# A change to a kernel

A Trainium2 kernel in raw Bass. Each change is traced through the code before it is run; then its result is given, and at the end why.

## The inputs

From the reference program:

~~~python
D_MODEL = 1024
BATCH = 1
SEQ = 256
DEPTH = 2
N_A = DEPTH // 2
N_B = DEPTH - N_A
HEAD_DIM = 64
MIX_WIDTH = D_MODEL
MEM_HEADS = 4
MEM_WIDTH = MEM_HEADS * HEAD_DIM
MEM_LEN = 256
CONV_CH = MIX_WIDTH - MEM_WIDTH
CONV_K = 3
NSA_HEADS = CONV_CH // HEAD_DIM
NSA_KV_GROUPS = 2
NSA_HPG = NSA_HEADS // NSA_KV_GROUPS
N_BRANCH = 3
NSA_Q_WIDTH = NSA_HEADS * HEAD_DIM
NSA_GATE_WIDTH = NSA_HEADS * N_BRANCH
CMP_LEN = 32
CMP_STRIDE = 16
CMP_HIDDEN = 256
SEL_BLOCK = 64
SEL_TOPK = 16
N_LOCAL_SEL = 2
WINDOW = 512
Q_BLOCK = 128
REL_BUCKETS = 32
REL_MAX_DIST = 1024
FF_DIM = 4 * D_MODEL
EPS = 1e-6
NEG = -1e30
FORCE_SCORE = 1e4
DEPTH_2 = 1
CHUNK = 64
NORM_EPS = 1e-6
RWKV_HEAD = 64
RWKV_WIDTH = D_MODEL
RWKV_HEADS = RWKV_WIDTH // RWKV_HEAD
DECAY_LORA = 64
AAA_LORA = 64
GATE_LORA = 128
RWKV_GN_EPS = 64e-5
RWKV_SPLITS = (RWKV_WIDTH, 2 * RWKV_WIDTH, 3 * RWKV_WIDTH, 3 * RWKV_WIDTH + DECAY_LORA, 3 * RWKV_WIDTH + DECAY_LORA + AAA_LORA)
SSD_WIDTH = 2 * D_MODEL
def setup_inputs(seed=0):
    out = dict(first_inputs(seed))
    for name, value in second_inputs(seed + 1).items():
        if name != "x":
            out[name + "_2"] = value
    return out
def setup_inputs(seed=0):
    import zlib
    import numpy as np
    out = dict(_drawn_inputs(seed))
    spreads = {}
    factors = {'b_q_gain': 5.214,
     'k_gain': 3.906,
     'mem_norm': 4.303,
     'mem_q_gain': 8.0,
     'mem_k_gain': 4.683,
     'b_gate_2': 3.558,
     'rwkv_w_decay_2': 4.713,
     'rwkv_k_k_2': 8.729,
     'rwkv_ln_g_2': 5.847,
     'rwkv_ln_b_2': 8.0,
     'ssd_norm_g_2': 3.428,
     'b_router_group_2': 38.469,
     'b_router_expert_2': 42.945,
     'cmp_pos': 2.811,
     'rwkv_r_k_2': 4.353,
     'ffn_norm_g_2': 4.361}
    for name, (base, spread) in spreads.items():
        noise = np.random.default_rng([zlib.crc32(name.encode()), seed]).standard_normal(out[name].shape)
        drawn = base * np.exp(spread * noise) if base else spread * noise
        out[name] = jnp.asarray(drawn.astype(out[name].dtype))
    for name, factor in factors.items():
        out[name] = (out[name] * factor).astype(out[name].dtype)
    return out
~~~

## The kernel

This version passes the check below. Parts that the changes do not touch are left out, as marked.

~~~python
from contextlib import ExitStack, contextmanager
import numpy as np
import concourse.bass as bass
from concourse import mybir
F32 = mybir.dt.float32
F32R = mybir.dt.float32r
BF16 = mybir.dt.bfloat16
I32 = mybir.dt.int32
ALU = mybir.AluOpType
ACT = mybir.ActivationFunctionType
AX = mybir.AxisListType
P = 128
S = 256
NT = S // P
D = 1024
KD = D // P
# ... lines 17 to 29 left out
NC = S // CMP_S - 1
# ... lines 31 to 33 left out
RC = RW // P
LORA = 64
CT = 64
CH = S // CT
R_COLS = 3 * RW + 2 * LORA + P
SW = 2048
SH = SW // HD
SG = 4
# ... lines 42 to 45 left out
NE, NG, EPG, DE = 32, 4, 8, 512
RING = 4
SLOTS = 64
FAR = 1024.0
UC = 512
# ... lines 51 to 57 left out
    parts = {}
# ... lines 59 to 88 left out
class Chain:
    def __init__(self, eng, sem):
        self.eng, self.sem, self.n = eng, sem, 0
# ... lines 92 to 95 left out
def three(pe, dst, left, right, start, stop):
    inside = not (start or stop)
# ... lines 98 to 103 stand in the diff
        self.turned, self.led, self.left = turned, led, left
    def tensor(self, pe, x_ready=None):
        if x_ready is not None:
            pe.wait_ge(x_ready, NT)
        for c in range(KD // 2):
            for t in range(NT):
                mm = pe.transpose(self.bank(c)[:, t * P:(t + 1) * P], self.x(t, c), self.ident)
            mm.then_inc(self.turned, 1)
    def scalar(self, act):
        for c in range(KD // 2):
            act.wait_ge(self.turned, c + 1)
            act.activation(self.part[:, c, 0:S], self.bank(c), ACT.Copy, scale=self.gain(c)).then_inc(self.led, 1)
    def vector(self, dve):
        for c in range(KD // 2):
            dve.wait_ge(self.led, c + 1)
            dve.scalar_tensor_tensor(self.part[:, c, S:], self.bank(c), self.gain(c),
                                     self.part[:, c, 0:S].bitcast(F32), ALU.mult, ALU.subtract).then_inc(self.left, 1)
class Stream:
    def __init__(self, slots, sems):
        self.slots, self.sems = slots, sems
        self.src = []
        self.need = {}
        self.done = {}
        self.issued = 0
    def count(self):
        loads = [0] * RING
        for n, src in enumerate(self.src):
# ... lines 131 to 133 left out
    def view(self, n):
        _, kc, cols = self.src[n]
        return self.slots[:, n % RING, 0:kc * cols].rearrange("p (k c) -> p k c", k=kc)
# ... lines 137 to 140 left out
        src, kc, cols = self.src[n]
        before = [u for u in range(n - RING, -1, -RING) if self.src[u] is not None][:1]
        assert not before or before[0] < end
        if before and before[0] in self.done:
            sp.wait_ge(*self.done[before[0]])
        dst = self.view(n) if len(src.shape) == 3 else self.slots[:, n % RING, 0:kc * cols]
        sp.dma_start(dst, src).then_inc(self.sems[n % RING], 16)
    def prefetch(self, sp, end, ahead=0):
# ... lines 149 to 152 left out
def program(nc, a, out, at, dumps=()):
    with ExitStack() as ctx:
        seen = {}
        def sb(name, shape, dt=F32, on=None, side=None):
            seen[name] = seen.get(name, 0) + 1
            name = name if seen[name] == 1 else f"{name}_{seen[name]}"
            return (on or ctx).enter_context(nc.sbuf_tensor(name, shape, dt, side=side) if side
                                              else nc.sbuf_tensor(name, shape, dt))
        used, cooling = [], []
        def sem(name):
            used.append(nc.alloc_semaphore(name=f"{name}_{len(seen)}_{len(used)}"))
            return used[-1]
# ... lines 165 to 173 left out
        def meeting():
            with nc.Block() as block:
                yield block
            end_stage()
        ps = ctx.enter_context(nc.psum_tensor("ps", [P, 8, 512], F32))
# ... lines 179 to 182 left out
        hT = sb("hT", [P, KD, S])
        sb("right_edge", [P, 24], side="right")
        def c_(name):
            lo, hi = at[name]
            return const[:, lo:hi]
        ident = c_("ident")
# ... lines 189 to 194 left out
                    def _(sp):
                        sp.dma_start(dd, t[tuple(slice(None) for _ in t.shape)]).then_inc(ds, 16)
                        sp.wait_ge(ds, 16)
        stream = Stream(slots, [ctx.enter_context(nc.semaphore(f"weights_landed_{s}")) for s in range(RING)])
        unit = {}
# ... lines 200 to 207 left out
        def columns(w, c0, c1, rows=D):
# ... lines 209 to 246 left out
        def keep_warm(pe, n, bank=7):
            nought = c_("noughts").bitcast(BF16)
            for _ in range(n):
                pe.matmul(ps[:, bank], nought[:, 0:P], nought[:, 0:UC], start=True, stop=True)
        def stage(name, n_jobs, produce, consume, on_vector=lambda j: j % 2 == 0, uses=(), loads=(), ahead=0):
# ... lines 252 to 257 left out
            with meeting() as block:
# ... lines 259 to 268 left out
                def _(dve):
                    chain = Chain(dve, chain_v)
                    for j in range(n_jobs):
                        if on_vector(j):
                            dve.wait_ge(full, j + 1)
                            consume(dve, j, bank(j), chain, True).then_inc(free_v, 1)
                @block.scalar
                def _(act):
                    chain = Chain(act, chain_a)
                    for j in range(n_jobs):
                        if not on_vector(j):
                            act.wait_ge(full, j + 1)
                            consume(act, j, bank(j), chain, False).then_inc(free_a, 1)
                @block.sync
                def _(sp):
                    for dst, src in loads:
                        sp.dma_start(dst, src).then_inc(loaded, 16)
                    if uses:
                        stream.prefetch(sp, max(dict(uses)) + 1, ahead)
# ... lines 288 to 294 stand in the diff
            followed, next_hi = sem(name + "_followed"), sem(name + "_next_hi")
            half_chunks = KD // 2
# ... lines 297 to 303 left out
            for _, _, products in units:
# ... lines 305 to 310 left out
                whole[1].append((full, n_full) if done else (used, n_used))
            with ExitStack() as on:
                own = pair is None
# ... lines 314 to 336 stand in the diff
                    for n in range(len(units)):
# ... lines 338 to 355 stand in the diff
                        def _(pool):
# ... lines 357 to 373 stand in the diff
                                    for k in range(step.start, step.stop):
                                        c = first_chunk + half * half_chunks + k
# ... lines 376 to 396 left out
                    def _(act):
                        chain = Chain(act, chain_a)
                        def split_w(n, s):
# ... lines 400 to 404 left out
                            act.activation(w[0][:, s, :], raw[:, s, :], ACT.Copy).then_inc(w_hi, 1)
                        def split_h(g, s):
                            c = slice(groups[g] + s.start, groups[g] + s.stop)
                            act.activation(pair[0][:, c, :], src[:, c, :], ACT.Copy).then_inc(h_hi, 1)
                        def empty(j):
# ... lines 410 to 412 left out
                            if act_then:
# ... lines 414 to 430 stand in the diff
                        def split_h(g, s):
                            dve.wait_ge(h_hi, after(g, s))
                            c = slice(groups[g] + s.start, groups[g] + s.stop)
                            dve.tensor_tensor(pair[1][:, c, :], src[:, c, :], pair[0][:, c, :].bitcast(F32),
                                              ALU.subtract).then_inc(h_lo, 1)
# ... lines 436 to 439 left out
                        def later(j):
# ... lines 441 to 458 stand in the diff
        def feature_products(u0, n_chunks):
            products = [(j, "feature", (j % 4) * P, P, None, True, True) for j in range(n_chunks)]
            return [(u0 + j // 4, 0, products[j:j + 4]) for j in range(0, n_chunks, 4)]
        def token_products(u0, n_units, width=UC):
# ... lines 463 to 466 left out
        def feature_chunk(pe, u, c0, width, dst, src=None):
# ... lines 468 to 471 left out
        def token_tile(pe, u, c0, width, t, dst, src=None, first=True, last=True):
# ... lines 473 to 487 left out
        cols = sb("cols", [P, 3, P])
# ... lines 489 to 510 left out
        for name, _, n in gain_rows:
# ... lines 512 to 518 left out
        first = ctx.enter_context(ExitStack())
# ... lines 520 to 527 left out
        def opening(mem, rows, table, hb, kn, kv, sq, st):
# ... lines 529 to 545 left out
            with meeting() as block:
# ... lines 547 to 683 left out
                def _(pe):
# ... lines 685 to 727 left out
                    for pair in range(MW // P):
                        pe.wait_ge((xT_v, xT_a)[pair], 1)
                        for t in range(NT):
# ... lines 731 to 744 stand in the diff
                    @block.scalar
# ... lines 746 to 751 stand in the diff
                            if in_parts or c % 2:
                                act.wait_ge(turned, c + 1)
                            for gname, g0, (hi, lo) in in_parts:
                                act.activation(hi[:, c, :], ps[:, c, 0:S], ACT.Copy, scale=col(gname, g0 + c))\
                                    .then_inc(led, 1)
# ... lines 757 to 760 left out
                    def _(dve):
# ... lines 762 to 764 left out
                        for h in range(2):
# ... lines 766 to 771 stand in the diff
                                for gname, g0, dst in plain:
                                    dve.tensor_scalar(dst[:, c, :], ps[:, c, 0:S], col(gname, g0 + c), None, ALU.mult)
                            for n, (gname, g0, (hi, lo)) in enumerate(in_parts):
                                dve.wait_ge(led, c * len(in_parts) + n + 1)
# ... lines 776 to 788 left out
                    def _(pool):
                        pool.wait_ge(squares, NT)
                        pool.tensor_scalar(stat[:, 0, :], stat[:, 0, :], EPS, None, ALU.add).then_inc(squares, 1)
                        pool.wait_ge(squares, NT + 1)
                        pool.tensor_tensor(stat[:, 1, :], stat[:, 0, :], c_("minus_half")[:, 0:NT], ALU.pow)\
                            .then_inc(rooted, 1)
                    @block.sync
                    def _(sp):
                        if sync:
                            sync(sp)
# ... lines 799 to 802 left out
                def _(pe):
                    keep_warm(pe, warm)
                @block.scalar
                def _(act):
                    for dst, src, sq, st, g, k in items:
                        act.activation(sq, src, ACT.Square, scale=HD ** -0.5 / k).then_inc(sums, 1)
                    for n, (dst, src, sq, st, g, k) in enumerate(items):
                        act.wait_ge(means, 2 * n + 2)
                        act.activation(st[:, 1], st[:, 0], ACT.Sqrt).then_inc(roots, 1)
# ... lines 812 to 834 left out
        def attention(name, items, cat, cT=None):
# ... lines 836 to 846 left out
            with ExitStack() as on:
# ... lines 848 to 867 left out
                with meeting() as block:
# ... lines 869 to 990 left out
                    def _(act):
# ... lines 992 to 1019 left out
                        def empty(i):
                            it = items[i]
                            for o, c0, c1 in it["empty"]:
                                act.wait_ge(given, given_after[i + 1])
# ... lines 1024 to 1026 left out
                        for i in range(n + 2):
                            if i < n:
                                exps(i)
                            if 1 <= i <= n:
# ... lines 1031 to 1054 stand in the diff
                    mm = pe.transpose(bank[:, t * P:(t + 1) * P], src[:, t, j * P:(j + 1) * P], ident)
                return mm
# ... lines 1057 to 1063 left out
        def turn_into_pair(name, src, chunks, pair, scale=None):
            turned, led, left = sem(name + "_turned"), sem(name + "_hi"), sem(name + "_lo")
# ... lines 1066 to 1075 left out
                def _(act):
                    for c in range(chunks):
                        act.wait_ge(turned, c + 1)
                        act.activation(pair[0][:, c, :], ps[:, c % 8, 0:S], ACT.Copy, scale=scale(c) if scale else 1.0)\
                            .then_inc(led, 1)
                @block.vector
                def _(dve):
                    for c in range(chunks):
                        dve.wait_ge(led, c + 1)
                        dve.scalar_tensor_tensor(pair[1][:, c, :], ps[:, c % 8, 0:S], scale(c) if scale else 1.0,
                                                 pair[0][:, c, :].bitcast(F32), ALU.mult, ALU.subtract)\
                            .then_inc(left, 1)
# ... lines 1088 to 1262 left out
        def conv_layer(kn, first):
            with ExitStack() as on:
# ... lines 1265 to 1318 left out
                def turn(pe, j, bank):
                    of, pair = divmod(j, MW // P)
                    for t in range(NT):
                        src = (qn[:, t], kn[:, 1, t])[of]
                        mm = pe.transpose(bank[:, t * P:(t + 1) * P], src[:, pair * P:(pair + 1) * P], ident)
                    return mm
                stage("mem_turns", 2 * MW // P, turn, lambda eng, j, bank, chain, vector:
                      copy(eng, vector, (qT[:, j] if j < 2 else mem_kT[:, 1, j - 2]), bank[:, 0:S]))
                inner.close()
# ... lines 1328 to 1334 stand in the diff
                sq = sb("mq_sq", [P, NT, MW], on=on)
# ... lines 1336 to 1393 left out
                    def _(pe):
                        keep_warm(pe, 10)
# ... lines 1396 to 1417 left out
                def turn(pe, j, bank):
                    for k in range(2):
                        mm = pe.transpose(bank[:, k * P:k * P + G * NC], hidden[:, j, k * P:(k + 1) * P],
                                          ident[0:G * NC, 0:G * NC])
                    return mm
# ... lines 1423 to 1602 left out
        def nsa_layer(sh, first, keys, held):
            with ExitStack() as on:
# ... lines 1605 to 1628 left out
                for t in range(NT):
# ... lines 1630 to 1632 left out
                    for k0 in range(0, NH // 2, pairs):
# ... lines 1634 to 1648 left out
                        items.append(dict(
# ... lines 1650 to 1656 left out
                            empty=[(0, 0, 4)] * (done == 4) + [(1, 0, 4)] * (done == NH // 2)))
                attention("nsa", items, cat, cT)
# ... lines 1659 to 1666 stand in the diff
                r = sb("rw_r", [P, RC, S], on=on)
# ... lines 1668 to 1670 left out
                with ExitStack() as on2:
                    shifted = sb("rw_shifted", [P, 2, S + 1], on=on2)
                    raw = lambda j: (r, k, v, lora)[j // RC][:, j % RC, :]
                    def consume(eng, j, bank, chain, vector):
# ... lines 1675 to 1678 left out
                        chain(eng.tensor_tensor(raw(j), bank[:, 0:S], sh[:, 1:], ALU.subtract))
                        return eng.tensor_tensor(raw(j), raw(j), sh[:, 0:S], ALU.add)
# ... lines 1681 to 1687 stand in the diff
                    bh = sb("rw_b", [P, RC, S], on=on2)
                    kh = sb("rw_k", [P, RC, S], on=on2)
# ... lines 1690 to 1695 left out
                    with ExitStack() as on3:
                        rwkv_chunks(on3, flat(v), flat(r), flat(k), gate, bonus, qr, bh, kh, flat(kk), carry)
# ... lines 1698 to 1727 stand in the diff
            tmp = sb("rw_tmp", [P, RC, S], on=on)
            sums = sb("rw_sums", [P, RC * CH, CT], on=on)
# ... lines 1730 to 1990 left out
                def _(pe):
                    for n, (g, p, s) in enumerate(order):
                        if s >= 0:
                            pe.wait_ge(taken, n - 1)
                            products(pe, g, p, s).then_inc(made, 1)
# ... lines 1996 to 2132 left out
        def ssd(keep):
            HG = SH // SG
            GW = SW // SG
            with ExitStack() as on:
# ... lines 2137 to 2140 left out
                with ExitStack() as on2:
# ... lines 2142 to 2161 left out
                    with meeting() as block:
                        @block.tensor
                        def _(pe):
# ... lines 2165 to 2195 left out
                            for i, src in enumerate((z_, u_)):
                                for t in range(NT):
                                    lo = (i * NT + t) * SH
# ... lines 2199 to 2205 stand in the diff
                                if n < 2:
                                    act.wait_ge(stream.sems[u0 % RING], stream.need[u0])
                                else:
                                    act.wait_ge(stream.sems[(u0 + n // 2) % RING], stream.need[u0 + n // 2])
                                    act.wait_ge(full, 2 * (n - 1))
                                raw, w = piece(n)
                                act.activation(w[0][:, s, :], raw[:, s, :], ACT.Copy).then_inc(w_hi, 1)
# ... lines 2213 to 2250 left out
                        def _(dve):
                            dve.wait_ge(dt_full, 1)
                            dve.tensor_scalar(z_, ps[0:SH, 7, 0:S], ssd_cols[:, 0:1], None, ALU.add).then_inc(dt_in, 1)
                            def split_w(n, s):
                                dve.wait_ge(w_hi, n + 2 if s.stop == KD else 1)
                                raw, w = piece(n)
                                dve.tensor_tensor(w[1][:, s, :], raw[:, s, :], w[0][:, s, :].bitcast(F32), ALU.subtract)\
                                    .then_inc(w_lo, 1)
# ... lines 2259 to 2265 left out
                            def other_taps(j):
                                dve.wait_ge(raw_out, j + 1)
                                d = part(j)
                                for tap in (2, 1, 0):
                                    back = 3 - tap
                                    last = dve.scalar_tensor_tensor(d[:, back:], raws[:, j % n_raw, 0:S - back],
# ... lines 2272 to 2339 left out
                with meeting() as block:
# ... lines 2341 to 2351 left out
                    def _(pe):
# ... lines 2353 to 2393 left out
                                    turn_y(g - 2, hg - 1)
# ... lines 2395 to 2400 stand in the diff
                            act.wait_ge(z_made, NT * g + t + 1)
# ... lines 2402 to 2440 left out
                    def _(pool):
                        for g in range(SG):
                            pool.wait_ge(means, g + 1)
                            pool.tensor_tensor(st[:, 1, g], st[:, 0, g], c_("minus_half")[:, 0:NT], ALU.pow)\
                                .then_inc(roots, 1)
                    @block.vector
                    def _(dve):
# ... lines 2448 to 2470 left out
                        def inputs(g):
                            if g >= 2:
                                dve.wait_ge(given, (g - 1) * HG)
                            for t in range(NT):
                                last = dve.tensor_tensor(per_head(xdt[:, g % 2, t, :]),
# ... lines 2476 to 2497 left out
                        def take_lo(g, half):
                            dve.wait_ge(y_hi, 2 * g + half + 1)
                            for c in range(2):
                                j = n_gc * g + 2 * half + c
                                last = dve.scalar_tensor_tensor(y_pair[1][:, j, :], y_bank(g, half)[:, c * S:(c + 1) * S],
# ... lines 2503 to 2528 left out
                        take_lo(SG - 2, 1)
                        scale(SG - 1)
# ... lines 2531 to 2546 stand in the diff
                    branch, half = divmod(j // NT, 2)
# ... lines 2548 to 2550 left out
                    if branch:
                        dve.tensor_tensor(part(by_a), part(by_a), src, ALU.add)
                split_stage("gate", token_products(ug, 4), lambda eng, j, bank, chain, vector:
# ... lines 2554 to 2564 stand in the diff
            landed = sem("router_landed")
            def load(sp):
                for lo, w in ((0, a["w_router_group_2"][0]), (NG, a["w_router_expert_2"][0])):
                    n = w.shape[1]
                    sp.dma_start(wr[:, :, lo:lo + n], w.rearrange("(k p) c -> p k c", p=P)).then_inc(landed, 16)
# ... lines 2570 to 2572 left out
        def router(flag, scaled, h_tok, rank, wr, gate_parts, eye, rows, stored):
            with ExitStack() as on:
# ... lines 2575 to 2598 left out
                with meeting() as block:
# ... lines 2600 to 2638 left out
                    def _(dve):
# ... lines 2640 to 2717 left out
                        dve.tensor_copy(rows[:, :], ps[0:NE, 3, 0:S]).then_inc(taken, 1)
                        dve.wait_ge(turned, 2)
                        dve.tensor_copy(flag[:, :], ps[0:1, 0, S:S + 1])
                    @block.sync
# ... lines 2722 to 2728 stand in the diff
            def load(sp):
                for s in range(MORE):
                    src, kc, _ = stream.src[unit["moe"] + RING + s]
# ... lines 2732 to 2770 left out
                def view(n):
                    return slot(n).rearrange("p (k c) -> p k c", k=4 if n % 3 == 2 else KD)
# ... lines 2773 to 3105 left out
        ahead = ctx.enter_context(ExitStack())
# ... lines 3107 to 3127 left out
        ahead.close()
# ... lines 3129 to 3136 stand in the diff
                    by_b = sb("by_b", [P, NT, D], on=on2)
                    bias = sb("gate_bias", [P, 2 * D], on=on2)
# ... lines 3139 to 3173 left out
         "w_exp_up_2 w_exp_down_2 final_norm_g_2").split()
# ... lines 3175 to 3181 stand in the diff
    for n in ("w_exp_gate_2", "w_exp_up_2", "w_exp_down_2"):
        w = arrays["in_" + n][0]
        rows, cols = w.shape[1:]
# ... lines 3185 to 3192 left out
~~~

## The check

Each version is built for the chip and then run in the instruction-level simulator with its race detector on. The run must end, and the outputs must be finite and agree with the reference within bounds. A version can fail by a data race, a semaphore race, a deadlock, NaN or inf, wrong values, a read of memory that it has not written, or a refusal by the build. The simulator fills memory that was never written with NaN and refuses most reads of bytes that still belong to an earlier tile.

## Change 1, to the kernel above

~~~diff
--- before.py
+++ after.py
@@ -98,6 +98,39 @@
     pe.matmul(dst, left[0], right[0], start=start, stop=False, skip_group_check=inside)
     pe.matmul(dst, left[0], right[1], start=False, stop=False, skip_group_check=inside)
     return pe.matmul(dst, left[1], right[0], start=False, stop=stop, skip_group_check=inside)
+class Ahead:
+    def __init__(self, stream, u, ring, pieces, in_ring=True):
+        self.stream, self.u, self.ring, self.pieces, self.in_ring = stream, u, ring, pieces, in_ring
+    def raw(self, j):
+        half = self.stream.src[self.u][1] // 2
+        return self.stream.view(self.u)[:, j * half:(j + 1) * half, :]
+    def part(self, p, j):
+        _, kc, cols = self.stream.src[self.u]
+        return self.ring[p][:, j, 0:kc // 2 * cols].rearrange("p (k c) -> p k c", c=cols)
+    def scalar(self, act, led):
+        act.wait_ge(self.stream.sems[self.u % RING], self.stream.need[self.u])
+        for j in range(self.pieces):
+            act.activation(self.part(0, j), self.raw(j), ACT.Copy).then_inc(led, 1)
+    def vector(self, dve, led):
+        for j in range(self.pieces):
+            dve.wait_ge(led, j + 1)
+            dve.tensor_tensor(self.part(1, j), self.raw(j), self.part(0, j).bitcast(F32), ALU.subtract)
+class TurnedIn:
+    def __init__(self, count, produce, bank, part, rounds, need, turned, led, left):
+        self.count, self.produce, self.bank, self.part = count, produce, bank, part
+        self.rounds, self.need, self.turned, self.led, self.left = rounds, need, turned, led, left
+    def tensor(self, pe):
+        for g in range(self.count):
+            self.produce(pe, g).then_inc(self.turned, 1)
+    def scalar(self, act, r):
+        for g in range(*self.rounds[r]):
+            act.wait_ge(self.turned, g + 1)
+            act.activation(self.part(0, g), self.bank(g), ACT.Copy).then_inc(self.led, 1)
+    def vector(self, dve, r):
+        for g in range(*self.rounds[r]):
+            dve.wait_ge(self.led, g + 1)
+            dve.tensor_tensor(self.part(1, g), self.bank(g), self.part(0, g).bitcast(F32), ALU.subtract)\
+                .then_inc(self.left, 1)
 class Turning:
     def __init__(self, x, bank, ident, part, gain, turned, led, left):
         self.x, self.bank, self.ident, self.part, self.gain = x, bank, ident, part, gain
@@ -288,7 +321,8 @@
                     if loads:
                         sp.wait_ge(loaded, 16 * len(loads))
         def split_stage(name, units, consume, src, pair=None, depth=3, on_vector=lambda j: j % 2 == 0, loads=(),
-                        act_then=None, dve_then=None, on_pool=None, early=None, ahead=0, warm_after=0, turning=None):
+                        act_then=None, dve_then=None, on_pool=None, early=None, ahead=0, warm_after=0, turning=None, given=None,
+                        turned_in=None):
             full, used, free_v, free_a = (sem(f"{name}_{s}") for s in ("full", "used", "free_v", "free_a"))
             w_hi, w_lo, h_hi, h_lo = (sem(f"{name}_{s}") for s in ("w_hi", "w_lo", "h_hi", "h_lo"))
             chain_v, chain_a, loaded = sem(name + "_chain_v"), sem(name + "_chain_a"), sem(name + "_loaded")
@@ -314,23 +348,33 @@
                 if own:
                     pair = [sb(f"{name}_h_{part}", [P, len(groups) * half_chunks, S], F32R, on=on)
                             for part in ("hi", "lo")]
-                w_split = [sb(f"{name}_w_{part}", [P, depth, half_chunks * UC], F32R, on=on) for part in ("hi", "lo")]
+                w_split = given.ring if given and given.in_ring else \
+                    [sb(f"{name}_w_{part}", [P, depth, half_chunks * UC], F32R, on=on) for part in ("hi", "lo")]
+                n_given = given.pieces if given else 0
+                assert not given or given.u == units[0][0]
                 def piece(n):
                     u = units[n // 2][0]
                     raw = stream.view(u)[:, (n % 2) * half_chunks:(n % 2 + 1) * half_chunks, :]
                     cols = stream.src[u][2]
+                    if n < n_given and not given.in_ring:
+                        return raw, [given.part(p, n) for p in range(2)]
                     return raw, [p[:, n % depth, 0:half_chunks * cols].rearrange("p (k c) -> p k c", c=cols)
                                  for p in w_split]
                 def steps(n):
                     return [slice(0, 1), slice(1, 2), slice(2, half_chunks)] if n == 0 else [slice(0, half_chunks)]
                 def after(n, s):
                     return n + 3 if s.stop == half_chunks else s.stop
-                def programme(split_w, split_h, empty, later=None, split_next=None, turn=None):
+                def w_after(n, s):
+                    return n + 1 - n_given if n_given else after(n, s)
+                def programme(split_w, split_h, empty, later=None, split_next=None, turn=None, turn_in=None):
                     for n in range(min(depth, n_pieces)):
-                        for s in steps(n):
+                        for i, s in enumerate(steps(n)):
                             if own and n < len(groups):
                                 split_h(n, s)
-                            split_w(n, s)
+                            if n >= n_given:
+                                split_w(n, s)
+                            if turn_in and n == 0:
+                                turn_in(i)
                     if own:
                         for g in range(depth, len(groups)):
                             split_h(g, slice(0, half_chunks))
@@ -338,18 +382,18 @@
                         for p in (2 * n + depth, 2 * n + 1 + depth):
                             if p < n_pieces:
                                 split_w(p, slice(0, half_chunks))
-                        if early and n == len(units) - 1:
+                        at_end = n == len(units) - 1
+                        if later and n:
+                            for j in whole[0][n - 1]:
+                                later(j)
+                        if early and at_end:
                             split_next()
-                        if turn and n == len(units) - 1:
+                        if turn and at_end:
                             turn()
                         for j in whole[0][n]:
                             empty(j)
-                        if later:
-                            for j in whole[0][n - 1] if n else ():
+                            if later and at_end:
                                 later(j)
-                    if later:
-                        for j in whole[0][-1]:
-                            later(j)
                 with meeting() as block:
                     if on_pool:
                         @block.gpsimd
@@ -357,17 +401,22 @@
                             on_pool(pool, free_v, nth)
                     @block.tensor
                     def _(pe):
-                        keep_warm(pe, 8)
+                        keep_warm(pe, 2 if turned_in else 8 if not given else 5 if own else 2)
+                        if turned_in:
+                            turned_in.tensor(pe)
                         for n, (u, first_chunk, products) in enumerate(units):
                             for half in range(2):
                                 _, w = piece(2 * n + half)
                                 for step, (job, kind, c0, width, t, first, last) in \
                                         [(s, p) for s in steps(2 * n + half) for p in products]:
                                     if job == products[0][0]:
-                                        pe.wait_ge(w_lo, after(2 * n + half, step))
+                                        if 2 * n + half >= n_given:
+                                            pe.wait_ge(w_lo, w_after(2 * n + half, step))
                                         if own:
                                             g = groups.index(first_chunk + half * half_chunks)
                                             pe.wait_ge(h_lo, after(g, step))
+                                    if turned_in and 2 * n + half < 2 and turned_in.need(2 * n + half, step, t):
+                                        pe.wait_ge(turned_in.left, turned_in.need(2 * n + half, step, t))
                                     if half == 0 and first and job >= n_banks:
                                         b = job - n_banks
                                         pe.wait_ge(free_v if on_vector(b) else free_a, nth(b))
@@ -414,17 +463,15 @@
                                 act.wait_ge(free_v, nth(j))
                                 act_then(act, j).then_inc(followed, 1)
                         def split_next():
-                            w, raw, u = early
-                            act.wait_ge(stream.sems[u % RING], stream.need[u])
-                            for j in range(2):
-                                act.activation(w[0][:, j], raw(j), ACT.Copy).then_inc(next_hi, 1)
+                            early.scalar(act, next_hi)
                         programme(split_w, split_h, empty, split_next=split_next,
-                                  turn=turning and (lambda: turning.scalar(act)))
+                                  turn=turning and (lambda: turning.scalar(act)),
+                                  turn_in=turned_in and (lambda r: turned_in.scalar(act, r)))
                     @block.vector
                     def _(dve):
                         chain = Chain(dve, chain_v)
                         def split_w(n, s):
-                            dve.wait_ge(w_hi, after(n, s))
+                            dve.wait_ge(w_hi, w_after(n, s))
                             raw, w = piece(n)
                             dve.tensor_tensor(w[1][:, s, :], raw[:, s, :], w[0][:, s, :].bitcast(F32), ALU.subtract)\
                                 .then_inc(w_lo, 1)
@@ -441,18 +488,16 @@
                             dve.wait_ge(followed, j + 1)
                             dve_then(dve, j, chain)
                         def split_next():
-                            w, raw, u = early
-                            for j in range(2):
-                                dve.wait_ge(next_hi, j + 1)
-                                dve.tensor_tensor(w[1][:, j], raw(j), w[0][:, j].bitcast(F32), ALU.subtract)
+                            early.vector(dve, next_hi)
                         programme(split_w, split_h, empty, later if dve_then else None, split_next,
-                                  turning and (lambda: turning.vector(dve)))
+                                  turning and (lambda: turning.vector(dve)),
+                                  turned_in and (lambda r: turned_in.vector(dve, r)))
                     @block.sync
                     def _(sp):
                         for dst, source in loads:
                             sp.dma_start(dst, source).then_inc(loaded, 16)
                         for n, (u, _, _) in enumerate(units):
-                            stream.done[u] = (w_lo, 2 * (n + 1) + 2)
+                            stream.done[u] = (w_lo, 2 * (n + 1) + (2 if not n_given else -n_given))
                         stream.prefetch(sp, units[-1][0] + 1, ahead)
                         if loads:
                             sp.wait_ge(loaded, 16 * len(loads))
@@ -731,14 +776,14 @@
                             mm = pe.transpose(ps[:, 4 + pair, t * P:(t + 1) * P], kn[:, 0, t, pair * P:(pair + 1) * P],
                                               ident)
                         mm.then_inc(k_turned, 1)
-        def norm(name, src, outs, scaled=None, sync=None):
+        def norm(name, src, outs, scaled=None, sync=None, early=None):
             with ExitStack() as on:
                 if scaled is None:
                     scaled = sb(name + "_scaled", [P, NT, D], on=on)
                 stat = sb(name + "_stat", [P, 2, NT], on=on)
                 squares, rooted, scaled_v, scaled_a = \
                     (sem(name + s) for s in ("_squares", "_rooted", "_scaled_v", "_scaled_a"))
-                turned, led = sem(name + "_turned"), sem(name + "_led")
+                turned, led, next_hi = (sem(name + s) for s in ("_turned", "_led", "_next_hi"))
                 in_parts = [o for o in outs if isinstance(o[2], list)]
                 plain = [o for o in outs if not isinstance(o[2], list)]
                 with meeting() as block:
@@ -746,6 +791,8 @@
                     def _(act):
                         act.activation(scaled[:, 0, :], src[:, 0, :], ACT.Square, scale=D ** -0.5,
                                        accum_out=stat[:, 0, 0:1]).then_inc(squares, 1)
+                        if early:
+                            early.scalar(act, next_hi)
                         act.wait_ge(rooted, 1)
                         act.activation(scaled[:, 1, :], src[:, 1, :], ACT.Copy, scale=stat[:, 1, 1:2]).then_inc(scaled_a, 1)
                         for c in range(KD):
@@ -766,6 +813,8 @@
                             half = slice(h * UC, (h + 1) * UC)
                             dve.tensor_scalar(scaled[:, 0, half], src[:, 0, half], stat[:, 1, 0:1], None, ALU.mult)\
                                 .then_inc(scaled_v, 1)
+                        if early:
+                            early.vector(dve, next_hi)
                         for c in range(KD):
                             if c % 2 == 0:
                                 dve.wait_ge(turned, c + 1)
@@ -1031,24 +1080,28 @@
                                 take(i - 1)
                             if i >= 2:
                                 empty(i - 2)
+        def ahead_of(name, u, on, depth, side=None, in_ring=True):
+            return Ahead(stream, u, [sb(f"{name}_w{'' if in_ring else '0'}_{s}", [P, depth, KD // 2 * UC], F32R, on=on,
+                                        side=side) for s in ("hi", "lo")], 1, in_ring)
         def mlp_first(layer, on):
             u = unit[f"mlp{layer}"]
-            w = [sb(f"mlp{layer}_w0_" + s, [P, 2, KD // 2, UC], F32R, on=on, side="right") for s in ("hi", "lo")]
+            w = [sb(f"mlp{layer}_w0_" + s, [P, 2, KD // 2 * UC], F32R, on=on, side="right") for s in ("hi", "lo")]
             h_near = sb(f"mlp{layer}_h_near", [P, KD // 2, 2 * S], F32R, on=on, side="right")
-            return (w, lambda j: stream.view(u)[:, j * KD // 2:(j + 1) * KD // 2, :], u), h_near
+            return Ahead(stream, u, w, 2), h_near
         def half_turning(name, layer, half, part, bank):
             turned, led, left = (sem(f"{name}_{s}") for s in ("turned", "led", "left"))
             c0 = half * KD // 2
             return Turning(lambda t, c: x[:, t, (c0 + c) * P:(c0 + c + 1) * P], bank, ident, part,
                            lambda c: col("mlp_norm", layer * KD + c0 + c), turned, led, left)
-        def add_projection(name, u0, src, early=None, layer=None, h_near=None):
+        def add_projection(name, u0, src, early=None, layer=None, h_near=None, given=None, pair=None,
+                           turned_in=None):
             def consume(eng, j, bank, chain, vector):
                 half, t = divmod(j, NT)
                 dst = x[:, t, half * UC:(half + 1) * UC]
                 return eng.tensor_tensor(dst, dst, bank, ALU.add)
             turning = h_near is not None and half_turning(name, layer, 0, h_near, lambda c: ps[:, 4 + c, 0:S])
             split_stage(name, token_products(u0, 2), consume, src, on_vector=lambda j: True, depth=2, early=early,
-                        turning=turning)
+                        turning=turning, given=given, pair=pair, turned_in=turned_in)
         def turn_into(name, src, chunks, dst, dst0=0, scale=None):
             def produce(pe, j, bank):
                 for t in range(NT):
@@ -1328,7 +1381,7 @@
                 attention("mem_attn0", [memory_item(0, t, qT, nconv, [(1, 2, 4)]) for t in range(NT)], cat)
                 early, h_near = mlp_first(0, first)
                 add_projection("out0", unit["out0"], cat, early, 0, h_near)
-                return early[0], h_near
+                return [w[:, :, :].rearrange("p j (k c) -> p j k c", c=UC) for w in early.ring], h_near
         def memory_queries(layer, q, qT):
             with ExitStack() as on:
                 qn = sb("mq_n", [P, NT, MW], on=on)
@@ -1659,8 +1712,8 @@
                 inner.close()
                 early, h_near = mlp_first(1, first)
                 add_projection("out1", unit["out1"], cat, early, 1, h_near)
-                return early[0], h_near
-        def rwkv(by_a):
+                return [w[:, :, :].rearrange("p j (k c) -> p j k c", c=UC) for w in early.ring], h_near
+        def rwkv(by_a, first, held):
             with ExitStack() as on:
                 lora = sb("rw_lora", [P, 2, S], on=on)
                 v = sb("rw_v", [P, RC, S], on=on)
@@ -1681,7 +1734,8 @@
                     n_ch = R_COLS // P
                     split_stage("rwkv_in", feature_products(u0, n_ch), consume, hT, on_vector=lambda j: True,
                                 loads=[(w_da[0:LORA, :], a["rwkv_w_decay_2"][0]), (w_da[LORA:P, :], a["rwkv_w_a_2"][0]),
-                                       (w_g, a["rwkv_w_g_2"][0])])
+                                       (w_g, a["rwkv_w_g_2"][0])], given=first)
+                held.close()
                 flat = lambda z: z[:, :, :].rearrange("p c s -> p (c s)")
                 with ExitStack() as on2:
                     qr = sb("rw_qr", [P, RC * CH, 2 * CT], on=on2)
@@ -1698,30 +1752,19 @@
                 pair = [sb("yaT_" + part, [P, RC, S], F32R, on=on) for part in ("hi", "lo")]
                 rows = lambda t: slice(t * HD, (t + 1) * HD)
                 y_of = flat(k).rearrange("p (n c f) -> p n c f", n=CH, c=RC)
-                turned, led = sem("ya_turned"), sem("ya_led")
-                with meeting() as block:
-                    @block.tensor
-                    def _(pe):
-                        for n in range(CH):
-                            for c in range(RC):
-                                for hp in range(2):
-                                    mm = pe.matmul(ps[rows(hp), n, c * CT:(c + 1) * CT], y_of[rows(hp), n, c, :],
-                                                   c_("ident64")[rows(hp), :], start=True, stop=True)
-                            mm.then_inc(turned, 1)
-                    @block.scalar
-                    def _(act):
-                        for n in range(CH):
-                            act.wait_ge(turned, n + 1)
-                            act.activation(pair[0][:, :, n * CT:(n + 1) * CT],
-                                           ps[:, n].rearrange("p (c s) -> p c s", c=RC), ACT.Copy).then_inc(led, 1)
-                    @block.vector
-                    def _(dve):
-                        for n in range(CH):
-                            dve.wait_ge(led, n + 1)
-                            part = slice(n * CT, (n + 1) * CT)
-                            dve.tensor_tensor(pair[1][:, :, part], ps[:, n].rearrange("p (c s) -> p c s", c=RC),
-                                              pair[0][:, :, part].bitcast(F32), ALU.subtract)
-                project("up_rwkv", unit["up_rwkv"], None, by_a, pair=pair)
+                turned, led, left = (sem("ya_" + s) for s in ("turned", "led", "left"))
+                def turn(pe, n):
+                    for c in range(RC):
+                        for hp in range(2):
+                            mm = pe.matmul(ps[rows(hp), n, c * CT:(c + 1) * CT], y_of[rows(hp), n, c, :],
+                                           c_("ident64")[rows(hp), :], start=True, stop=True)
+                    return mm
+                turned_in = TurnedIn(CH, turn, lambda n: ps[:, n].rearrange("p (c s) -> p c s", c=RC),
+                                     lambda p, n: pair[p][:, :, n * CT:(n + 1) * CT],
+                                     [(0, 2), (2, CH), (CH, CH)],
+                                     lambda piece, step, t: CH // NT * (t + 1) if piece == 0 else None,
+                                     turned, led, left)
+                project("up_rwkv", unit["up_rwkv"], None, by_a, pair=pair, turned_in=turned_in)
         def rwkv_prepare(on, lora, r, k, v, w_da, w_g, qr, bh, kh, kk, carry, bonus, gate):
             dec = sb("rw_dec", [P, RC, S], on=on)
             aa = sb("rw_a", [P, RC, S], on=on)
@@ -2199,7 +2242,7 @@
                                     mm = pe.transpose(ps[:, 6, lo:lo + SH], src[:, t * P:(t + 1) * P], ident[0:SH, 0:SH])
                             mm.then_inc(dt_turned, 1)
                             pe.wait_ge(xs_out, nx // 2)
-                            keep_warm(pe, 24)
+                            keep_warm(pe, 9)
                         @block.scalar
                         def _(act):
                             def split_w(n, s):
@@ -2395,6 +2438,8 @@
                         for g in (SG - 2, SG - 1):
                             for half in range(2):
                                 turn_y(g, half)
+                                if g == SG - 1:
+                                    keep_warm(pe, 7)
                     @block.scalar
                     def _(act):
                         def open_z(g, t):
@@ -2531,16 +2576,18 @@
                         for half in range(2):
                             take_lo(SG - 1, half)
             return y_pair
-        def project(name, u0, src, dst, parts=1, pair=None, depth=3, loads=()):
+        def project(name, u0, src, dst, parts=1, pair=None, depth=3, loads=(), given=None, turned_in=None):
             units = [(u0 + half * parts + r, r * KD, [(half * NT + t, "token", 0, UC, t, r == 0, r == parts - 1)
                                                       for t in range(NT)])
                      for half in range(2) for r in range(parts)]
             split_stage(name, units, lambda eng, j, bank, chain, vector:
                         copy(eng, vector, dst[:, j % NT, (j // NT) * UC:(j // NT + 1) * UC], bank),
-                        src, pair=pair, depth=depth, loads=loads)
+                        src, pair=pair, depth=depth, loads=loads, given=given,
+                        turned_in=turned_in)
         def merge(by_a, by_b, bias, gates):
             with ExitStack() as on:
                 ug = unit["gate"]
+                out_first = ahead_of("out2", unit["out2"], on, 1, in_ring=False)
                 cols_of = lambda j: slice((j // NT) * UC, (j // NT + 1) * UC)
                 gate_of = lambda j: gates[:, j % NT, cols_of(j)]
                 def weigh(dve, j, chain):
@@ -2554,11 +2601,18 @@
                             eng.tensor_tensor(gate_of(j), bank, bias[:, cols_of(j)], ALU.add),
                             hT, on_vector=lambda j: True,
                             act_then=lambda act, j: act.activation(gate_of(j), gate_of(j), ACT.Sigmoid),
-                            dve_then=weigh, warm_after=26)
-            with ExitStack() as on:
-                mT = sb("mergedT", [P, KD, S], on=on)
-                turn_into("merge_turn", by_a, KD, mT)
-                add_projection("out2", unit["out2"], mT)
+                            dve_then=weigh, early=out_first, warm_after=14, depth=2)
+                pair = [sb("mergedT_" + s, [P, KD, S], F32R, on=on) for s in ("hi", "lo")]
+                turned, led, left = (sem("merge_" + s) for s in ("turned", "led", "left"))
+                def turn(pe, c):
+                    for t in range(NT):
+                        mm = pe.transpose(ps[:, c, t * P:(t + 1) * P], by_a[:, t, c * P:(c + 1) * P], ident)
+                    return mm
+                turned_in = TurnedIn(KD, turn, lambda c: ps[:, c, 0:S], lambda p, c: pair[p][:, c, :],
+                                     [(0, 2), (2, 4), (4, KD)],
+                                     lambda piece, step, t: max(2, step.stop) if piece == 0 else KD,
+                                     turned, led, left)
+                add_projection("out2", unit["out2"], None, given=out_first, pair=pair, turned_in=turned_in)
         NR = NG + NE
         def router_inputs(on):
             wr = sb("w_router", [P, KD, NR], on=on)
@@ -2722,7 +2776,7 @@
                     def _(sp):
                         sp.wait_ge(taken, 1)
                         sp.dma_start(gate_row, rows[:, :]).then_inc(stored, 16)
-        MORE = 5
+        MORE = 6
         def more_slots(on):
             more = sb("moe_slots", [P, MORE, KD * UC], on=on)
             landed_more = [on.enter_context(nc.semaphore(f"moe_landed_{s}")) for s in range(MORE)]
@@ -3129,8 +3183,10 @@
         first.close()
         with ExitStack() as on:
             by_a = sb("by_a", [P, NT, D], on=on)
-            norm("n4", x, [("attn_norm", 0, hT)])
-            rwkv(by_a)
+            with ExitStack() as on2:
+                rwkv_first = ahead_of("rwkv_in", unit["rwkv"], on2, 3, side="right")
+                norm("n4", x, [("attn_norm", 0, hT)], early=rwkv_first)
+                rwkv(by_a, rwkv_first, on2)
             with ExitStack() as on2:
                 with ExitStack() as on3:
                     yb_pair = ssd(on3)
@@ -3175,7 +3231,7 @@
 def kernel(**inputs):
     import concourse.bacc as bacc
     from concourse.bass_utils import run_bass_kernel_spmd
-    nc = bacc.Bacc("TRN2", target_bir_lowering=False, num_devices=1)
+    nc = bacc.Bacc("TRN2", target_bir_lowering=False, num_devices=1, dynamic_dma_scratch_size=2048)
     const, at = constants()
     arrays = {f"in_{n}": np.ascontiguousarray(inputs[n]) for n in NAMES}
     arrays["in_const"] = const
~~~

### Trace

1. Hunks in order.
- New `Ahead`: splits one unit's half-pieces into a ring one stage early. New `TurnedIn`: PE turns into PSUM banks, ACT takes hi, DVE takes lo, semaphores `turned`, `led`, `left`.
- `split_stage`: new `given` and `turned_in`; `w_split` may be the given ring; `piece`, `w_after`, `programme`, the PE waits and `stream.done` change; `later` moves.
- `norm`: `early`, semaphore `next_hi`.
- `ahead_of`, `mlp_first`, `add_projection`: new forms; the layer returns rearrange the rings.
- `rwkv(by_a, first, held)`: ring given on the right side, closed after `rwkv_in`; the separate turning meeting becomes `turned_in` of `up_rwkv`.
- `ssd`: `keep_warm` 24 to 9, and a new `keep_warm(pe, 7)` in the tail, bank 7.
- `project`, `merge`: pass-through; the gate gets `depth=2` and `early=out_first`; out2 gets `given`, `pair`, `turned_in`.
- `MORE` 5 to 6; `dynamic_dma_scratch_size=2048`.

2. Do the counts of w_hi and w_lo agree with one given piece? In `rwkv_in`, 7 units make 14 pieces and `n_given = 1`. Piece 0 skips `split_w`, so its three steps add nothing. Piece 1 is one step: w_hi=1, w_lo=1, and `n + 1 - n_given` = 1. Piece 2 gives 2, piece 13 gives 13. Without a given, piece 0 counts 1, 2, 3 and piece 1 gives 4 = `n + 3`. `stream.done` for unit n is 2(n+1)-1, which is `w_after` of piece 2n+1. Agreed. Piece 0 still runs its three `split_h` steps, and PE waits on `h_lo` by `after(g, step)`, unchanged.

3. Is the given ring the one PE reads? `part(p, 0)` is `ring[p][:, 0, 0:kc // 2 * cols]`; `piece(0)` is `p[:, 0 % 3, 0:half_chunks * cols]`. With kc=8 they are the same bytes. For out2, `not given.in_ring` returns `given.part(p, 0)`, in a buffer of its own, so ring slot 0 there is first filled by piece 2. The last DVE writes of `early.vector` carry no increment; the meeting ends between the stages, and `early` in the out stages of the passing code relied on that same boundary for the same kind of write. The body of `end_stage`, called at that boundary, is left out.

4. Does `early` in the norm stall? ACT: Square, then a wait on `stream.need[u]`, one Copy incrementing `next_hi`, then `rooted`. DVE: two `scaled_v` increments, then `next_hi` 1, then `turned`. ACT needs nothing from DVE before `next_hi`, and pool needs only `squares`. No cycle. Whether unit "rwkv" was issued before this stage depends on `prefetch`, lines 149 to 152, left out. The assert `before[0] < end` shows loads may run up to RING units beyond a stage, and `mlp_first` reads unit `end` in the same manner. Nothing printed contradicts the load being out.

5. The slot of the early unit: can it be overwritten before piece 1 is split? The next occupant waits `(w_lo, 1)`, DVE's increment after piece 1 is read. Piece 0's raw reads ended in the earlier stage. Closed by the `stream.done` line.

6. `turned_in` in `up_rwkv`. CH=4. PE: two warm matmuls into bank 7, then turns into banks 0 to 3, turned 1 to 4. ACT order: split_w(0, 0:1), g=0,1; split_w(0, 1:2), g=2,3; split_w(0, 2:4), empty range; then pieces 1, 2. DVE keeps the same order, so there is no cycle between the two. PE job 0 (t=0) waits w_lo 1 and left 2; job 1 waits left 4. Tokens of t=0 are chunks 0 and 1, of t=1 chunks 2 and 3. Piece 1 gets None, but PE has passed left 4 in order. Every read of `pair` is covered.

7. Do product banks collide with turned banks? `bank` is left out; the out stages turn into banks `4 + c` beside four jobs, which points to jobs 0 to 3 in banks 0 to 3. Job 0 in bank 0 after left 2: banks 0 and 1 have been read by ACT and DVE. Job 1 in bank 1 after left 4. The Trainium skill's page on PSUM forbids two engines in one bank and quadrant; ACT on bank g+1 with DVE on bank g is disjoint, and DVE waits `led` for the same bank.

8. `turned_in` in out2. KD=8, banks 0 to 7. Needs: piece 0 steps stop at 1, 2, 4, giving 2, 2, 4; piece 1 gives 8. Step 0 reads chunk 0 and writes banks 0 and 1, vacated at left 2. Step 2 reads chunks 2 and 3, left 4. Later jobs come after 8. ACT calls all three rounds during n=0, before split_w(1), so left reaches 8 without PE products. Warm writes bank 7 before turn c=7 on the same engine, and matmuls complete in program order. Closed.

9. The moved `later`, with the gate at depth 2. Units 0 to 3, jobs 2n and 2n+1. DVE n=1: split 4, 5; later(0), later(1); empty(2), empty(3). `followed` ≥ 1 comes from ACT empty(0), at n=0, ahead of ACT's n=1. n=3: later(4), later(5), `split_next`, empty(6), later(6), empty(7), later(7). ACT n=3: `split_next`, empty(6), which waits free_v from DVE empty(6). In `split_next` DVE waits only for `next_hi`, which ACT gives first. The load of out2 at that point reuses a slot freed by w_lo of the gate's own units, already split. No cycle. by_a: later(2) at n=2 precedes empty(6), and later(6) waits through free_v and `followed` of job 6, so its update is ordered.

10. Space. Gate stage: out_first 16 KiB plus rings 32 against 48 before, level. Out2: 16+16+32=64 KiB against mergedT 8 plus own pair 16 plus 32, eight more, but only equal to the gate's peak (16+16+32). `rwkv_in`: 48 KiB moves to the right and is closed by `held.close()` before the prepare buffers; the caller's second exit finds an empty stack. MORE adds 4096×4 = 16384 bytes. If the scratch was the 16 KiB the Trainium skill's SBUF page gives, cutting it to 2048 returns 14336, net 2048 more at that stage; the total cannot be formed from the printed lines. `slot(n)` and its reuse are left out; all kinds, k=8×512 and k=4×1024, fit one slot.

11. `keep_warm(pe, 7)` in the ssd tail: bank 7 after each turn of the last group. Is bank 7 being read then? `y_bank` and the stage's bank map are in omitted lines, so the place stays open. Shortening the other warm run only removes writes.

12. Other callers: `early[0]` is replaced by rings rearranged to `p j (k c) -> p j k c`, the old shape; ACT Copy to F32R and DVE subtract with one PSUM input remain legal operands.

13. Weighing: no printed line yields a fault. The open places are bank 7 in the ssd tail, a possible PSUM race, and the 2 KiB of space for MORE. The riskiest new access that could be followed is out2's product into banks 0 and 1 while later turns are still being read, closed by `max(2, step.stop) if piece == 0 else KD`. The forecast is that it passes.

Verdict before the run: it passes the check (chance of passing: 68 in 100).

### Result

The version passed the check.

## Why change 1 passed

A near version failed with a data race:

~~~text
RaceCondition: Single-core race (core 0)
READ(rwkv_in_h_hi) without proper synchronization with prior op WRITE(rwkv_in_h_hi) which is Activation instruction #354, but this READ is only synchronized with Activation instructions through #353.
Prior Instruction I-5499 : ACT Activation out=[dt.float32r@rwkv_in_h_hi_set:[[2048, 128], [1, 256]]] in=[dt.float32@hT_set:[[2048, 128], [1, 256]], 0, 1, 0] func=ActivationFunctionType.Copy  update:S[rwkv_in_h_hi_108_6]++1
[cut]
~~~

From that version to this one:

~~~diff
--- before.py
+++ after.py
@@ -413,9 +413,9 @@
                                         if 2 * n + half >= n_given:
                                             pe.wait_ge(w_lo, w_after(2 * n + half, step))
-                                    if turned_in and 2 * n + half < 2 and turned_in.need(2 * n + half, step, t):
-                                        pe.wait_ge(turned_in.left, turned_in.need(2 * n + half, step, t))
                                         if own:
                                             g = groups.index(first_chunk + half * half_chunks)
                                             pe.wait_ge(h_lo, after(g, step))
+                                    if turned_in and 2 * n + half < 2 and turned_in.need(2 * n + half, step, t):
+                                        pe.wait_ge(turned_in.left, turned_in.need(2 * n + half, step, t))
                                     if half == 0 and first and job >= n_banks:
                                         b = job - n_banks
~~~

The easiest place to break is piece 0 of `rwkv_in`. With `given=first`, `n_given` is 1, so `if 2 * n + half >= n_given` skips the `w_lo` wait. The stage also splits its own `hT`, so for that piece `pe.wait_ge(h_lo, after(g, step))` is the only printed wait between PE and the new `rwkv_in_h_hi` and `rwkv_in_h_lo`.

In the passing version `if own:` sits under `if job == products[0][0]:`. For piece 0, `after(g, step)` asks for 1, 2 and 3. DVE raises `h_lo` only after waiting on `h_hi`, so the wait covers both halves.

In the near version the `turned_in` test stands between, and `if own:` falls into its body. `rwkv_in` passes no `turned_in`, so the wait is never issued. The message fits: Activation #354 writes 256 columns of `rwkv_in_h_hi`, one chunk, and raises `rwkv_in_h_hi`'s semaphore, while the READ is synchronized only through #353. The reader's engine is cut off; it is likely a PE matmul of piece 0.

For later pieces the `w_lo` wait remains, and DVE calls `split_h` before `split_w`, which is why piece 0 is the exposed one. The rule, that a read must be synchronized with the write before it, comes from the message; the Trainium skill's overview agrees that engines synchronize only through semaphores.

The trace in hindsight. The forecast was right. Step 2 decided it: it saw piece 0 skip the `w_lo` split and PE still wait on `h_lo` by `after(g, step)`. It did not say that this is then the only wait for piece 0, and step 13 ranked out2's banks as riskier. Recounted: 14 pieces, `done` for the first unit 1, out2 needs 2, 2, 4 and 8, and the `MORE` growth 16384 bytes all hold. Steps 4, 7, 9 (where out2's slot falls) and 11 leaned on left-out lines. The pass settles the space doubt of step 10 and, for the simulator, the bank 7 doubt of step 11 and the prefetch doubt of step 4; it settles nothing about a run on the chip.

To carry over. When a change lets a first piece skip one wait because its weights were made earlier, list what still orders that piece's other operand, and check under which `if` that remaining wait is nested for a stage that lacks the optional argument.
